# A change to a kernel

A Trainium2 kernel in raw Bass. Each change is traced through the code before it is run; then its result is given, and at the end why.

## The inputs

From the reference program:

~~~python
D_MODEL = 1024
BATCH = 1
SEQ = 1024
DEPTH = 1
HEAD_DIM = 64
N_HEADS = 4
BRANCH_W = N_HEADS * HEAD_DIM
N_BRANCH = 4
Q_BLOCK = 128
CMP_BLOCK = 32
SEL_BLOCK = 64
SEL_TOPK = 16
NSA_WINDOW = 512
SWA_WINDOW = 128
SWA_KV_HEADS = 2
RET_CHUNK = 128
RMS_EPS = 1e-6
LN_EPS = 1e-5
NEG_INF = -1e30
TINY = 1e-30
FORCED_SCORE = 1e4
IN_WIDTHS = (
    BRANCH_W, 6 * HEAD_DIM, 3 * N_HEADS, BRANCH_W,
    BRANCH_W, SWA_KV_HEADS * HEAD_DIM, SWA_KV_HEADS * HEAD_DIM, BRANCH_W,
    BRANCH_W, BRANCH_W, BRANCH_W, BRANCH_W,
    BRANCH_W, BRANCH_W, BRANCH_W, BRANCH_W,
)
IN_W = sum(IN_WIDTHS)
IN_OFFSETS = tuple(int(v) for v in np.cumsum(IN_WIDTHS)[:-1])
D_MIX = D_MODEL
D_CONF = D_MIX // 4
D_ATT = D_MIX // 4
D_SC = D_MIX // 4
D_POOL = D_MIX - D_CONF - D_ATT - D_SC
N_ATT_HEADS = D_ATT // HEAD_DIM
CONF_KERNEL = 31
SC_KERNEL = 3
POOL_WINDOWS = (2, 4, 8, 16)
N_POOL_GROUPS = len(POOL_WINDOWS)
POOL_GROUP_DIM = D_POOL // N_POOL_GROUPS
D_FF = 4 * D_MODEL
def setup_inputs(seed=0):
    out = dict(first_inputs(seed))
    for name, value in second_inputs(seed + 1).items():
        if name != "x":
            out[name + "_2"] = value
    return out
def setup_inputs(seed=0):
    import zlib
    import numpy as np
    out = dict(_drawn_inputs(seed))
    spreads = {}
    factors = {'b_ada': 3.53,
     'norm_g': 3.641,
     'cmp_pos': 8.0,
     'sink': 200.0,
     'b_forget_2': 8.0,
     'conf_ln_g_2': 3.643,
     'conf_ln_b_2': 21.35,
     'pool_scale_2': 2.775,
     'g_ple_pre_2': 5.764}
    for name, (base, spread) in spreads.items():
        noise = np.random.default_rng([zlib.crc32(name.encode()), seed]).standard_normal(out[name].shape)
        drawn = base * np.exp(spread * noise) if base else spread * noise
        out[name] = jnp.asarray(drawn.astype(out[name].dtype))
    for name, factor in factors.items():
        out[name] = (out[name] * factor).astype(out[name].dtype)
    return out
~~~

## The kernel

This version passes the check below. Parts that the changes do not touch are left out, as marked.

~~~python
from contextlib import ExitStack
import numpy as np
import concourse.bass as bass
from concourse import mybir
ALU = mybir.AluOpType
ACT = mybir.ActivationFunctionType
F32 = mybir.dt.float32
F32R = mybir.dt.float32r
BF16 = mybir.dt.bfloat16
I32 = mybir.dt.int32
AX = mybir.AxisListType.X
P = 128
S = 1024
D = 1024
NC = D // P
NB = S // P
H = 4
DH = 64
BW = H * DH
HALF = 512
FF = 4 * D
NCMP = S // 32
TINY = 1e-30
NEG = -1e30
SLOPES = [2.0 ** (-8.0 * (h + 1) / H) for h in range(H)]
QSCALE = DH ** -0.5
BRANCHES = "DBCA"
NPROJ = {"D": ["v0", "v1", "t0", "t1", "q0", "q1", "k0", "k1"],
         "B": ["v0", "q0", "q1", "k0", "k1"],
         "C": ["v0", "v1", "q0", "q1", "k0", "k1"],
         "A": ["v0", "g1", "q0", "q1", "cmp", "k0", "k1"],
         "E": ["cb0", "ca0", "cb1", "ca1", "v0", "f", "q0", "k0", "v1", "q1", "k1"]}
NGATE = 3 * H
NEIGHTH = 8
UPS = FF // P // NEIGHTH
def list_blocks():
    blocks = []
    def proj(br):
        for name in NPROJ[br]:
            blocks.append(("F", br + name))
    def merge(br):
        for n in range(2):
            blocks.append(("F", br + "z%d" % n))
        for n in range(NC):
            blocks.append(("M", br + "m%d" % n))
# ... lines 46 to 62 left out
BLOCKS = list_blocks()
INDEX = {name: b for b, (_, name) in enumerate(BLOCKS)}
BLOCK_LEN = [{"F": 8 * P, "M": 10 * P, "D": 8 * P}[kind] for kind, _ in BLOCKS]
BLOCK_OFF = [P * int(v) for v in np.cumsum([0] + BLOCK_LEN)]
PARTS = {"F": 8, "M": 10, "D": 8}
def dense_part_events(names):
    return [("dense", INDEX[n], part) for n in names for part in range(PARTS[BLOCKS[INDEX[n]][0]])]
def last_part(ev):
    return ev[2] == PARTS[BLOCKS[ev[1]][0]] - 1
def weight(ev):
    if ev[0] == "soft":
        u, first, n = ev[1:]
        return 1.5 + sum(0.5 * unit(v)[4] for v in (u, u - 2) if first <= v < first + n)
    if ev[0] == "stick" and ev[1] < NSTICK:
        return 1.0 + (HALF - stick_q0(ev[1])) / P
    return 5.0 if ev[0] == "pause" else 2.0
NTAPS_EARLY = 28
def spread(dense, steps):
    total = sum(weight(ev) for ev in steps)
    out, done, passed = [], 0, 0.0
    for n, ev in enumerate(dense):
        out.append(ev)
        while done < len(steps) and passed + weight(steps[done]) / 2 <= (n + 1) * total / len(dense):
            passed += weight(steps[done])
            out.append(steps[done])
            done += 1
    return out + steps[done:]
def unit(u):
    ph, r = ("SWA", "SEL", "WIN", "FGT")[u // 32], u % 32
    if ph == "FGT":
        h, i = r // NB, r % NB
    else:
        h, i = 2 * (r // 16) + r % 2, r % 16 // 2
    lo = {"SWA": max(0, i - 1), "SEL": 0, "WIN": max(0, i - 4), "FGT": 0}[ph]
    return ph, h, i, lo, i + 1 - lo
KTILE = [{"SWA": unit(u)[1] // 2, "SEL": 0, "WIN": 1, "FGT": unit(u)[1] // 2}[unit(u)[0]] for u in range(128)]
KSPLITS = [u for u in range(128) if u == 0 or (unit(u)[0], KTILE[u]) != (unit(u - 1)[0], KTILE[u - 1])]
QKEY = [(unit(u)[0], unit(u)[1] // 2, unit(u)[2]) for u in range(128)]
QFIRST = [u for u in range(128) if u == 0 or QKEY[u] != QKEY[u - 1]]
QLAST = [u - 1 for u in QFIRST[1:]] + [127]
QID = [int(np.searchsorted(QFIRST, u, side="right")) - 1 for u in range(128)]
def batches(u):
    return -(-unit(u)[4] // 4)
FAC_STEPS = [2 if unit(u)[0] == "FGT" else 3 for u in range(128)]
FAC_END = [int(v) for v in np.cumsum(FAC_STEPS)]
BATCH_END = [int(v) for v in np.cumsum([batches(u) for u in range(128)])]
NRET, NSTICK, NSWA, NSEL, NWIN, NFGT = NB, H * 12, 32, 32, 32, 32
U_SWA, U_SEL, U_WIN, U_FGT = 0, 32, 64, 96
STICK = [(h, half, j) for h in range(H) for half in range(2) for j in range(4 * half + 3, -1, -1)]
STICK_DIAG = [j * P >= half * HALF for _, half, j in STICK]
DIAG_COUNT = [int(v) for v in np.cumsum(STICK_DIAG)]
def stick_q0(s):
    _, half, j = STICK[s]
    return max(0, j * P - half * HALF)
def soft_events(first, n):
    out = []
    for u in range(first, first + n + 3):
        if u < first + n and u in KSPLITS:
            out.append(("ksplit", u))
        out.append(("soft", u, first, n))
    return out
def proj_events(br):
    out, late = [], []
    for name in NPROJ[br]:
        out += dense_part_events([br + name]) + late
        late = [("turn", br + name)] if name[0] in "vtg" else []
    return out + late
def list_timeline():
    def merge_names(br):
        return [br + "m%d" % n for n in range(NC)]
    def z_events(br):
        ev = dense_part_events([br + "z0", br + "z1"])
        return ev + [("ytrans", br, 0), ("ytrans", br, 1)]
    tl = [("norm1",)]
    proj = proj_events("D")
    middle = proj.index(("dense", INDEX["Dk0"], 0))
    tl += proj[:middle] + [("gate_mod",)] + proj[middle:]
    ret = [("ret", n) for n in range(NB + 1)] + [("retnorm",)]
    tl += spread(proj_events("B"), ret)
    tl += z_events("D")
    tl += spread(dense_part_events(merge_names("D")), soft_events(U_SWA, NSWA))
    tl += proj_events("C")
    tl += z_events("B")
    tl += spread(dense_part_events(merge_names("B")), [("stick", s) for s in range(NSTICK + 3)])
    tl += proj_events("A")
    tl += z_events("C")
    tl += spread(dense_part_events(merge_names("C")),
                 [ev for s in range(5) for ev in (("cmp", s), ("pause",), ("pause",))]
                 + soft_events(U_SEL, NSEL + NWIN))
    tl += z_events("A")
    tl += dense_part_events(merge_names("A"))
    tl += [("split_merged",)]
    tl += dense_part_events("o%d" % n for n in range(NC))
    tl += [("norm2",)]
    proj = proj_events("E") + dense_part_events("E" + n for n in ("sh0", "sc0", "sb0", "sh1", "sc1", "sb1"))
    taps = proj.index(("dense", INDEX["Eca1"], PARTS["F"] - 1)) + 1
    soft = proj.index(("dense", INDEX["Ek0"], PARTS["F"] - 1)) + 1
    conv = [("conv", t, k) for t in range(2) for k in range(31)]
    steps = [("fprep", 0)] + soft_events(U_FGT, NFGT)
    rest = spread(proj[soft:], steps)
    after = PARTS["F"]
    tl += proj[:after] + [("x1",)] + proj[after:taps] + spread(proj[taps:soft], conv[:NTAPS_EARLY]) + spread(rest, conv[NTAPS_EARLY:])
    tl += spread(dense_part_events(["Ep0", "Ep1"])[:-2], [("conf", n) for n in range(5)])
    tl += dense_part_events(["Ep1"])[-2:]
    tl += [("mix",)]
    tl += dense_part_events("x%d" % n for n in range(NC))
    tl += [("norm3",)]
    for e in range(NEIGHTH):
        tl += dense_part_events("u%d_%d" % (e, n) for n in range(UPS))
        tl += dense_part_events("d%d_%d" % (e, n) for n in range(NC // 2))
    tl += [("norm4",)]
    tl += dense_part_events("g%d" % n for n in range(NC))
    tl += [("norm5",)]
    return tl
TIMELINE = list_timeline()
# ... lines 178 to 195 left out
TILE = number_tiles()
def last_tile(b):
    kind, name = BLOCKS[b]
    return TILE[name] + (1 if kind in "MD" else 0)
def table_layout():
    at, out = 0, {}
    for name, n in [("dist", S), ("ident", P), ("strict", P), ("tri", P), ("negones", P), ("ones", P),
                    ("up", P), ("low", P), ("cdist", NB * NCMP), ("cmask", NB * NCMP), ("gc", 2),
                    ("eps6", 1), ("eps5", 1), ("invw", 2), ("invc", 32)]:
        out[name] = (at, n)
        at += n
    return out, at
TABLES, NTABLE = table_layout()
VECS = {}
# ... lines 210 to 216 left out
NVEC = _at
RET_TABLE = 4 * P + 2 * P + 2 * P
CMP_W2 = 3 * DH
def build(nc, xT, pT, wstream, wada, vecs, tables, rtables, cw1, cw2, wpw, wpool, out):
    with ExitStack() as ctx:
        base = 16512
        K = 256
        def at(name, kib, shape, dt=F32):
            return nc.alloc_sbuf_tensor_at(name, shape, dt, offset=base + int(kib * 1024))
        def psum(name, shape):
            return ctx.enter_context(nc.psum_tensor(name, shape, F32))
        def sem(name):
            return ctx.enter_context(nc.semaphore(name))
# ... lines 230 to 260 left out
        brk = at("brk", 169, [P, 2, S])
        brv = at("brv", 177, [P, 2, NB, P])
        dq = at("dq", 64, [P, 2, S])
        dk = at("dk", 72, [P, 2, S])
# ... lines 265 to 275 left out
        zs = [at("zs%d" % i, 186 + 4 * i, [P, S]) for i in range(2)]
# ... lines 277 to 286 left out
        def small(name, shape, dt=F32):
            n = int(np.prod(shape[1:])) * (2 if dt == BF16 else 4)
            t = at(name, small_at[0], shape, dt)
            small_at[0] += (n + 31) // 32 * 32 / 1024
            return t
# ... lines 292 to 317 left out
        def t_(name, a=0, n=None):
            o, w = TABLES[name]
            return tab[:, o + a:o + (w if n is None else a + n)]
        def v_(name, a=0, n=None):
            o, w = VECS[name]
            return vec[:, o + a:o + (w if n is None else a + n)]
        slot = [psum("slot%d" % i, [P, S]) for i in range(2)]
# ... lines 325 to 329 left out
        res_dram = nc.dram_tensor("res_dram", [P, NC, S], F32, kind="Internal").ap()
# ... lines 331 to 335 left out
        x_lo2, pq_done, pq_used, tq_done, tq_added, n2_t, res_odd, turned = (
            sem(n) for n in ("x_lo2", "pq_done", "pq_used", "tq_done", "tq_added", "n2_t", "res_odd", "turned"))
        w_hi, w_lo, tile_done = sem("w_hi"), sem("w_lo"), sem("tile_done")
        slot_free = [sem("slot_free0"), sem("slot_free1")]
# ... lines 340 to 354 left out
            sem("c_%s" % n) for n in ("pos", "h", "hs", "kv", "kvs", "s", "sb", "e", "p", "t", "tb", "o", "y"))
        f_x, f_abs, f_log, f_c, f_ct, f_ci, f_bc, f_cb = (
            sem("f_%s" % n) for n in ("x", "abs", "log", "c", "ct", "ci", "bc", "cb"))
        conf_done, m_mean, m_cent, m_sq, m_var, m_std, m_hat, m_silu, m_pw, m_pool, m_pool_in, sc_done, pl_in, pl_done = (
            sem(n) for n in ("conf_done", "m_mean", "m_cent", "m_sq", "m_var", "m_std", "m_hat", "m_silu", "m_pw",
                             "m_pool", "m_pool_in", "sc_done", "pl_in", "pl_done"))
        pe_order = sem("pe_order")
        kh_done, kl_done, qh_done, ql_done, ada_acc, s_fac = (
            sem(n) for n in ("kh_done", "kl_done", "qh_done", "ql_done", "ada_acc", "s_fac"))
        nrow, m_rstd, m_row, x_shifted = (sem(n) for n in ("nrow", "m_rstd", "m_row", "x_shifted"))
        res_added, t_ready, napplied, mix_src, m_pw_in = (
            sem(n) for n in ("res_added", "t_ready", "napplied", "mix_src", "m_pw_in"))
        nblocks = len(BLOCKS)
        def wait_evacuated(eng, name, extra=0):
            g = TILE[name] + extra
            eng.wait_ge(slot_free[g % 2], g // 2 + 1)
        def wait_tile(eng, g):
            eng.wait_ge(tile_done, g + 1)
        def wait_split(eng, v, k):
            eng.wait_ge(x_lo if k % 2 else x_lo2, 4 * v + k // 2 + 1)
        def wait_all_split(eng, v):
            wait_split(eng, v, 6)
            wait_split(eng, v, 7)
        def wait_residual(eng, k, n):
            eng.wait_ge(res_odd if n % 2 else res_added, 4 * k + n // 2 + 1)
        NROW = {1: 1, 2: 2, 3: 3, 5: 4, 7: 5}
        def sum_banks(k):
            return [ps6[:], ps7[:]] if k else psb
        LAST_USE = {1: last_tile(INDEX["Am7"]), 2: last_tile(INDEX["o7"]), 3: last_tile(INDEX["Ep1"]),
                    4: last_tile(INDEX["x7"]), 5: last_tile(INDEX["u%d_%d" % (NEIGHTH - 1, UPS - 1)])}
        def operand_version(name):
            if name[0] in "DBCA":
                return 0
            return {"o": 1, "E": 2, "x": 3, "u": 4, "g": 5}[name[0]]
        def flat(t):
            a = t[:]
            return a.rearrange("p a b -> p (a b)") if len(a.shape) == 3 else a
# ... lines 392 to 396 left out
        def query_ids(u, first, count):
            ids = [QID[v] for v in ((u, u + 1) if u == first else (u + 1,)) if v < first + count and v in QFIRST]
            return ids
        def q_parts(m):
            ring = qpf if QKEY[QFIRST[m]][0] == "FGT" else qp
            return ring[:, m % 2, 0, :], ring[:, m % 2, 1, :]
        block = ctx.enter_context(nc.Block())
        @block.sync
        def _(sp):
# ... lines 406 to 414 left out
            def load_weights(b):
                if b >= 1:
                    sp.wait_ge(w_lo, b)
                n = BLOCK_LEN[b]
                src = wstream[BLOCK_OFF[b]:BLOCK_OFF[b] + P * n].rearrange("(p n) -> p n", p=P)
                sp.dma_start(raw[:, 0:n], src).then_inc(raw_in, 16)
# ... lines 421 to 424 left out
            for ev in TIMELINE:
# ... lines 426 to 443 left out
                elif ev[0] == "dense" and ev[2] == 0 and BLOCKS[ev[1]][1] == "x1":
                    sp.wait_ge(res_out, 16 * NC)
                    wait_tile(sp, TILE["yE1"])
                    wait_all_split(sp, 3)
                    sp.wait_ge(m_pool, 2)
                    for n in range(NC):
                        sp.dma_start(res[:, n, :], res_dram[:, n, :]).then_inc(res_in, 16)
                elif ev[0] == "norm4":
                    wait_tile(sp, last_tile(INDEX["d%d_%d" % (NEIGHTH - 1, NC // 2 - 1)]))
                    for n in range(2):
                        sp.dma_start(zs2[n][:], pT[:, n, :]).then_inc(p_in, 16)
# ... lines 455 to 460 left out
        def _(pe):
            mm_ = nc.tensor.matmul
            order = [0]
            def ordered(ins):
                order[0] += 1
                ins.then_inc(pe_order, 1)
                pe.wait_ge(pe_order, order[0])
            def wait_slot(g):
                if g >= 2:
                    pe.wait_ge(slot_free[g % 2], g // 2)
            def three(outs, k_w, k_x, b, hi, lo, first, last):
                for j, (w, x) in enumerate(((whi, hi), (whi, lo), (wlo, hi))):
                    for half in range(2):
                        o = mm_(outs[:, half * HALF:(half + 1) * HALF], w[b % 2][:, k_w, :],
                                x[:, k_x, half * HALF:(half + 1) * HALF],
                                start=first and j == 0, stop=last and j == 2)
                return o
            def dense(b, part):
                kind, name = BLOCKS[b]
                g = TILE[name]
# ... lines 481 to 515 left out
                        for half in range(2):
                            o = mm_(slot[(g + t) % 2][:, half * HALF:(half + 1) * HALF], w[:, kc, t, :],
                                    x[:, kc, half * HALF:(half + 1) * HALF],
                                    start=kc == 0 and j == 0, stop=kc == 3 and j == 2)
                    if kc == 3:
                        o.then_inc(tile_done, 1)
            def turn(name):
                g = TILE["turned " + name]
                rows = NGATE if name[1] == "g" else P
                z = zs[int(name[2])]
                wait_evacuated(pe, name)
                wait_slot(g)
                for tb in range(NB):
                    o = nc.tensor.transpose(slot[g % 2][:, tb * rows:(tb + 1) * rows], z[0:rows, tb * P:(tb + 1) * P],
                                            t_("ident")[0:rows, 0:rows])
                o.then_inc(tile_done, 1)
            def ytrans(g, n):
                wait_slot(g)
                for tb in range(NB):
                    o = nc.tensor.transpose(slot[g % 2][:, tb * P:(tb + 1) * P], ytok[:, tb, n * P:(n + 1) * P],
                                            t_("ident"))
                o.then_inc(tile_done, 1)
            def square_sums(place, src, first, last):
                for tb in range(NB):
                    o = mm_(ps7[:, place * NB + tb:place * NB + tb + 1], src[:, tb * P:(tb + 1) * P],
                            t_("ones", 0, 1), start=first and tb == 0, stop=last and tb == NB - 1,
                            skip_group_check=True)
                return o
            def column_sum(k, acc, added, n, place=0):
                pe.wait_ge(added, n)
                if place == 0:
                    pe.wait_ge(nstd, k)
                square_sums(place, acc, place == 0, True).then_inc(nsum, 1)
            def chunk_sums(k, j):
                if k:
                    pe.wait_ge(nstd, k)
                for n in range(NC):
                    pe.wait_ge(pq_done, 8 * j + n + 1)
                    for half in range(2):
                        o = mm_(sum_banks(k)[half], t_("ones"), sbuf[n % 2][:, half * HALF:(half + 1) * HALF],
                                start=n == 0, stop=n == 7)
                    if n < 7:
                        o.then_inc(pq_used, 1)
                o.then_inc(nsum, 1)
            def broadcast(k, place=0):
                pe.wait_ge(nrstd, k + 1)
                pe.wait_ge(napplied, k)
                for tb in range(NB):
                    o = mm_(ps4[:, tb * P:(tb + 1) * P], rrms[:, place, tb:tb + 1].to_broadcast([P, P]),
                            t_("ident"), start=True, stop=True)
                o.then_inc(nrow, 1)
            def retention(n):
                if n < NB:
                    if n == 0:
                        wait_evacuated(pe, "turned Dt1")
                        wait_evacuated(pe, "Dk1")
                        wait_evacuated(pe, "Dk0")
                        pe.wait_ge(mod_done, 2)
                    if n >= 2:
                        pe.wait_ge(r_st, n - 1)
                    for h in (0, 2, 1, 3):
                        if h == 1:
                            ordered(o)
                        r0 = DH * (h % 2)
                        o = mm_(psb[n % 2][:, h * P:(h + 1) * P], dk[r0:r0 + DH, h // 2, n * P:(n + 1) * P],
                                dq[r0:r0 + DH, h // 2, n * P:(n + 1) * P], start=True, stop=True)
# ... lines 582 to 609 left out
            def transposes(m, bi):
                nb = unit(m)[4]
                done = BATCH_END[m] - batches(m) + bi
                if done >= 1:
                    pe.wait_ge(s_ptsb, done)
                for c in range(4 * bi, min(nb, 4 * bi + 4)):
                    o = nc.tensor.transpose(ps6[:, (c - 4 * bi) * P:(c - 4 * bi + 1) * P],
                                            sring[m % 3][:, c * P:(c + 1) * P], t_("ident"))
                o.then_inc(s_pt, 1)
            def soft(u, first, count):
                m = u - 3
                if first <= m < first + count:
                    ph, h, i, lo, nb = unit(m)
                    pe.wait_ge(s_ptsb, BATCH_END[m])
                    if m in (U_FGT, U_FGT + NFGT // 2):
                        wait_evacuated(pe, "turned Ev%d" % (h // 2))
                    if m >= 1:
                        pe.wait_ge(s_norm, m)
# ... lines 628 to 638 left out
                m = u - 2
                if first <= m < first + count:
                    pe.wait_ge(s_exp, m + 1)
                    transposes(m, 0)
                if u < first + count:
                    ph, h, i, lo, nb = unit(u)
                    if u == first:
                        if ph == "SWA":
                            wait_evacuated(pe, "turned Bv0")
                            wait_evacuated(pe, "Bk1")
                            pe.wait_ge(masks_done, 1)
                            pe.wait_ge(ret_done, 1)
                        elif ph == "SEL":
                            pe.wait_ge(c_y, 4)
                        elif ph == "FGT":
                            wait_evacuated(pe, "Ef")
                    if u >= 1:
                        pe.wait_ge(s_biased, u)
                    r0 = DH * (h % 2)
# ... lines 658 to 677 left out
            def stick(s):
                if s < NSTICK:
# ... lines 680 to 682 left out
                    if s == 0:
                        wait_evacuated(pe, "Ck1")
                        wait_evacuated(pe, "Ck0")
                        wait_evacuated(pe, "turned Cv1")
                        pe.wait_ge(s_norm, NSWA)
                    if s >= 3:
# ... lines 689 to 771 left out
            def forget_prep(s):
                if s == 0:
                    pe.wait_ge(f_c, 1)
                    for tb in range(NB):
                        o = nc.tensor.transpose(ps7[:, tb * 4:tb * 4 + 4], ct[0:4, tb * P:(tb + 1) * P],
                                                t_("ident")[0:4, 0:4])
                    o.then_inc(f_ct, 1)
            pe.wait_ge(small_in, 32)
            def modulation(t):
                pe.wait_ge(ada_acc, {1: 1, 0: 2, 2: 3}[t])
                for n in range(NC):
                    o = mm_(ps6[:, 8 * t + n:8 * t + n + 1], ada_sum[t][:, n * P:(n + 1) * P], t_("ones", 0, 1),
                            start=True, stop=True)
                return o
# ... lines 786 to 889 left out
        def _(act):
            def split_weights(b):
                act.wait_ge(raw_in, 16 * (b + 1))
                if b >= 2:
                    wait_tile(act, last_tile(b - 2))
                n = BLOCK_LEN[b]
                nc.scalar.activation(flat(whi[b % 2])[:, 0:n], raw[:, 0:n], ACT.Copy).then_inc(w_hi, 1)
            def split_wide(k, src):
                nc.scalar.activation(xhi[:, k, :], src, ACT.Copy).then_inc(x_hi, 1)
            def square(k, j, n, src):
                if n == 0:
                    act.wait_ge(nsum, k)
                if n >= 3:
                    act.wait_ge(sq_added, 7 * j + n - 2)
                dst = pbuf[0] if n == 0 else sbuf[n % 2]
                nc.scalar.activation(dst[:], src, ACT.Square).then_inc(sq_done, 1)
            def chunk_square(j, n, src):
                if n < 2 and j:
                    act.wait_ge(nsum, (0, 4, 6)[j])
                if n >= 2:
                    act.wait_ge(pq_used, 7 * j + n - 1)
                nc.scalar.activation(sbuf[n % 2][:], src, ACT.Square).then_inc(pq_done, 1)
# ... lines 912 to 919 left out
                if k:
                    act.wait_ge(napplied, k)
                for half in range(2):
                    ins = nc.scalar.activation(pbuf[1][:, half * HALF:(half + 1) * HALF], sum_banks(k)[half],
                                               ACT.Sqrt, bias=t_("eps6"), scale=1.0 / D)
                ins.then_inc(nstd, 1)
            def evacuate(b):
                kind, name = BLOCKS[b]
                g = TILE[name]
                if name[0] in "DBCAE" and name[1] in "qk" and name[2:] in ("0", "1"):
                    wait_tile(act, g)
                    t = int(name[2])
                    q = name[1] == "q"
                    dst = ((dq if q else dk) if name[0] == "D" else (brq if q else brk))[:, t, :]
                    nc.scalar.activation(dst, slot[g % 2][:], ACT.Copy,
                                         scale=QSCALE if q else 1.0).then_inc(slot_free[g % 2], 1)
                elif name == "Acmp":
                    wait_tile(act, g)
                    nc.scalar.activation(acmp[:], slot[g % 2][:], ACT.Copy).then_inc(slot_free[g % 2], 1)
                elif name[0] in "DBCAE" and name[1] in "vtg":
                    br, t = name[0], int(name[2])
                    rows = NGATE if name[1] == "g" else P
                    wait_tile(act, g)
                    if name[1] == "t":
                        wait_tile(act, TILE["turned Dv%d" % t])
                    elif br == "B":
                        wait_tile(act, TILE["turned Dt%d" % t])
                    elif br == "C" and t == 0:
                        wait_evacuated(act, "Dm7", 1)
                    elif br == "C":
                        act.wait_ge(s_scores, NSWA)
                    elif br == "A" and t == 0:
                        act.wait_ge(sum_done, 8)
                    elif br == "A":
                        act.wait_ge(y_lo, 4)
                    elif br == "E" and t == 0:
# ... lines 956 to 958 left out
                    nc.scalar.activation(zs[t][0:rows, :], slot[g % 2][0:rows, :],
                                         ACT.Sigmoid if name[1] == "g" else ACT.Copy).then_inc(slot_free[g % 2], 1)
                elif name[0] in "DBCA" and name[1] == "z":
                    r, t = BRANCHES.index(name[0]), int(name[2])
                    wait_tile(act, g)
                    if r < 3:
                        wait_tile(act, TILE["turned " + ("Bv0", "Cv%d" % t, "Av0" if t == 0 else "Ag1")[r]])
                    elif t == 0:
                        act.wait_ge(sum_done, 8 * (r - 1))
                    else:
                        act.wait_ge(s_scores, U_FGT)
                    nc.scalar.activation(zs[t][:], slot[g % 2][:], ACT.Silu).then_inc(slot_free[g % 2], 1)
                elif name[0] in "DBCA" and name[1] == "m":
                    r, n = BRANCHES.index(name[0]), int(name[2])
# ... lines 973 to 977 left out
                    else:
                        act.wait_ge(sum_done, 8 * (r - 1) + n)
                    nc.scalar.activation(zs[0][:], slot[g % 2][:], ACT.Sigmoid).then_inc(slot_free[g % 2], 1)
                elif name[0] == "o":
                    wait_evacuated(act, name)
# ... lines 983 to 988 left out
                elif name == "Ef":
                    wait_tile(act, g)
                    nc.scalar.activation(ct[0:4, :], slot[g % 2][0:4, :], ACT.Identity, bias=v_("bf")[0:4, :]
                                         ).then_inc(slot_free[g % 2], 1)
                    act.wait_ge(f_abs, 1)
                    nc.scalar.activation(cb[0:4, :], cb[0:4, :], ACT.Exp, scale=-1.0).then_inc(act_chain, 1)
                    act.wait_ge(act_chain, NSTICK + 1)
                    nc.scalar.activation(cb[0:4, :], cb[0:4, :], ACT.Ln, bias=1.0).then_inc(f_log, 1)
                elif name in ("Ecb0", "Ecb1", "Esh0", "Esh1"):
# ... lines 998 to 1002 left out
                    if name == "Esh0":
                        wait_tile(act, TILE["turned Ev1"])
                    if name == "Esh1":
                        wait_evacuated(act, "Esc0")
                    z, f = (zs[0], ACT.Sigmoid) if name[1] == "c" else (zs[1], ACT.Copy)
                    nc.scalar.activation(z[:], slot[g % 2][:], f).then_inc(slot_free[g % 2], 1)
                elif name in ("Ep0", "Ep1"):
                    wait_tile(act, g)
                    if name == "Ep1":
                        wait_evacuated(act, "Esb1")
                    nc.scalar.activation((sx if name == "Ep0" else su)[:], slot[g % 2][:], ACT.Copy
                                         ).then_inc(slot_free[g % 2], 1)
                elif name[0] == "x":
                    n = int(name[1])
                    wait_tile(act, g)
                    if n == 0:
                        wait_all_split(act, 3)
                    nc.scalar.activation(mm[:, n, :], slot[g % 2][:], ACT.Copy).then_inc(slot_free[g % 2], 1)
                    wait_evacuated(act, name)
                    square(3, 1, n, mm[:, n, :])
                elif name[0] == "u":
                    e, n = (int(v) for v in name[1:].split("_"))
                    if e and n == 0:
                        wait_tile(act, last_tile(INDEX["d%d_%d" % (e - 1, NC // 2 - 1)]))
                    act.wait_ge(u_src, UPS * e + n + 1)
                    nc.scalar.activation(uhi[:, n, :], tbuf[n % 2][:], ACT.Copy).then_inc(u_hi, 1)
                elif name[0] == "d":
                    e, m = (int(v) for v in name[1:].split("_"))
                    for t in range(2):
# ... lines 1032 to 1037 left out
                        if e == 0:
                            wait_tile(act, gg)
                            nc.scalar.activation(mm[:, n, :], slot[gg % 2][:], ACT.Copy
                                                 ).then_inc(slot_free[gg % 2], 1)
                elif name[0] == "g":
                    n = int(name[1])
# ... lines 1044 to 1046 left out
                    else:
                        wait_evacuated(act, "g%d" % (n - 2), 1)
                    nc.scalar.activation(zs2[n % 2][:], slot[g % 2][:], ACT.Sigmoid).then_inc(slot_free[g % 2], 1)
                    wait_evacuated(act, name, 1)
                    square(7, 3, n, mm[:, n, :])
# ... lines 1052 to 1093 left out
            for ev in TIMELINE:
# ... lines 1095 to 1099 left out
                elif ev[0] == "ytrans":
                    br, n = ev[1], ev[2]
                    r = BRANCHES.index(br)
                    wait_evacuated(act, "y%s%d" % (br, n))
                    if r:
                        wait_tile(act, last_tile(INDEX[BRANCHES[r - 1] + "m7"]))
                    nc.scalar.activation(yhi[:, n, :], zs[n][:], ACT.Copy).then_inc(y_hi, 1)
                elif ev[0] == "retnorm":
                    act.wait_ge(r_var, 1)
                    nc.scalar.activation(st32[:, 2, :], st32[:, 1, :], ACT.Sqrt, bias=t_("eps5"),
                                         scale=1.0 / DH).then_inc(r_sq, 1)
                elif ev[0] == "soft":
                    if ev[2] == U_FGT and ev[1] < U_FGT + NFGT and unit(ev[1])[2] == 0:
                        h = unit(ev[1])[1]
                        act.wait_ge(f_bc, h + 1)
                        nc.scalar.activation(cb[:], ps4[:], ACT.Copy).then_inc(f_cb, 1)
                    for m in query_ids(*ev[1:]):
                        ph, t, i = QKEY[QFIRST[m]]
                        wait_evacuated(act, {"SWA": "B", "FGT": "E"}.get(ph, "A") + "q%d" % t)
                        if m >= 2:
                            act.wait_ge(s_scores, QLAST[m - 2] + 1)
                        nc.scalar.activation(q_parts(m)[0], brq[:, t, i * P:(i + 1) * P], ACT.Copy
                                             ).then_inc(qh_done, 1)
                    soft(ev[1], ev[2], ev[3])
                elif ev[0] == "ksplit":
                    u = ev[1]
                    ph, t = unit(u)[0], KTILE[u]
                    wait_evacuated(act, {"SWA": "B", "FGT": "E"}.get(ph, "A") + "k%d" % t)
                    if ph == "FGT":
                        act.wait_ge(res_out, 16 * NC)
                    else:
                        act.wait_ge(y_lo, 2 if ph == "SWA" else 6)
                    if u:
                        act.wait_ge(s_scores, u)
                    nc.scalar.activation((khif if ph == "FGT" else khi)[:], brk[:, t, :], ACT.Copy
                                         ).then_inc(kh_done, 1)
                elif ev[0] == "stick":
                    stick(ev[1])
                elif ev[0] == "cmp":
                    if ev[1] == 1:
                        act.wait_ge(c_h, 1)
# ... lines 1141 to 1144 left out
                        act.wait_ge(c_kv, 1)
                        nc.scalar.activation(kct[:], ps6[:, 0:NCMP], ACT.Copy).then_inc(c_kvs, 1)
                        nc.scalar.activation(vc4[:], ps7[:, 0:DH], ACT.Copy).then_inc(c_kvs, 1)
                    elif ev[1] == 2:
                        act.wait_ge(c_sb, 1)
# ... lines 1150 to 1155 left out
                elif ev[0] == "fprep":
                    act.wait_ge(f_ct, 1)
                    nc.scalar.activation(flat(ci), ps7[:, 0:4 * NB], ACT.Copy).then_inc(f_ci, 1)
                elif ev[0] == "norm1":
                    std(0)
# ... lines 1161 to 1185 left out
                elif ev[0] in ("norm3", "norm4"):
# ... lines 1187 to 1199 left out
                    if k == 5:
                        act.wait_ge(p_in, 32)
                        for n in range(2):
                            nc.scalar.activation(yhi[:, n, :], zs2[n][:], ACT.Copy).then_inc(y_hi, 1)
                elif ev[0] == "norm5":
                    std(7)
# ... lines 1206 to 1227 left out
        def _(pool):
            tt = nc.gpsimd.tensor_tensor
            def split_weights(b):
                n = BLOCK_LEN[b]
                pool.wait_ge(w_hi, b + 1)
                tt(flat(wlo[b % 2])[:, 0:n], raw[:, 0:n], flat(whi[b % 2])[:, 0:n].bitcast(F32),
                   ALU.subtract).then_inc(w_lo, 1)
            def split_wide(v, pos, k, src):
                if pos % 2:
                    pool.wait_ge(x_hi, 8 * v + pos + 1)
                    tt(xlo[:, k, :], src, xhi[:, k, :].bitcast(F32), ALU.subtract).then_inc(x_lo, 1)
            def add_square(j, n):
                if n:
                    pool.wait_ge(sq_done, 8 * j + n + 1)
                    if n > 1:
                        pool.wait_ge(sq_added, 7 * j + n - 1)
                    tt(pbuf[0][:], pbuf[0][:], sbuf[n % 2][:], ALU.add).then_inc(sq_added, 1)
            def split_narrow(n, src):
                pool.wait_ge(y_hi, n + 1)
                tt(ylo[:, n % 2, :], src, yhi[:, n % 2, :].bitcast(F32), ALU.subtract).then_inc(y_lo, 1)
            def add_residual(k):
                for n in range(1, NC, 2):
                    pool.wait_ge(t_ready, 8 * k + n + 1)
                    if k == 0:
                        pool.wait_ge(res_in, 16 * NC)
                    tt(res[:, n, :], res[:, n, :], mm[:, n, :], ALU.add).then_inc(res_odd, 1)
            chain = [0]
            def link(ins):
                chain[0] += 1
                ins.then_inc(pool_chain, 1)
                pool.wait_ge(pool_chain, chain[0])
# ... lines 1259 to 1274 left out
            for ev in TIMELINE:
                if ev[0] == "dense":
# ... lines 1277 to 1279 left out
                    if last_part(ev):
                        if name[0] in "BCA" and name[1] == "m":
                            r, n = BRANCHES.index(name[0]), int(name[2])
                            wait_evacuated(pool, name, 1)
                            tt(mm[:, n, :], mm[:, n, :], zs[0][:], ALU.add).then_inc(sum_done, 1)
                        elif name[0] == "o":
                            n = int(name[1])
# ... lines 1287 to 1376 left out
        def _(dve):
            v = nc.vector
            chain = [0]
            def link(ins):
                chain[0] += 1
                ins.then_inc(dve_chain, 1)
                dve.wait_ge(dve_chain, chain[0])
            def rstd(k):
                dve.wait_ge(nstd, k + 1)
                if k in NROW:
                    v.reciprocal(rrms[:, 0, :], rms[:, 0, :]).then_inc(nrstd, 1)
                    dve.wait_ge(nrow, NROW[k])
                    return ps4[:]
                v.reciprocal(pbuf[1][:], pbuf[1][:]).then_inc(nrstd, 1)
                dve.wait_ge(nrstd, k + 1)
                return pbuf[1][:]
            def scaled(dst, src, g, row, s_):
                v.scalar_tensor_tensor(out=dst, in0=src, scalar=g, in1=row, op0=ALU.mult, op1=ALU.mult
                                       ).then_inc(s_, 1)
            def add_residual(k, j, post):
                row = rstd(k)
                if j == 0:
                    dve.wait_ge(res_in, 16 * NC)
                for n in range(NC):
                    scaled(mm[:, n, :], mm[:, n, :], v_(post, n, 1), row, t_ready)
                    if n % 2 == 0:
                        dve.wait_ge(t_ready, 8 * j + n + 1)
                        v.tensor_tensor(res[:, n, :], res[:, n, :], mm[:, n, :], ALU.add).then_inc(res_added, 1)
            def applied(k, s_, n):
                dve.wait_ge(s_, n)
                if k:
                    dve.wait_ge(napplied, k)
                v.tensor_copy(token[:, 0:1], token[:, 1:2]).then_inc(napplied, 1)
            def copy_out(name, dst, extra=0):
                g = TILE[name] + extra
                wait_tile(dve, g)
                v.tensor_copy(dst, slot[g % 2][:]).then_inc(slot_free[g % 2], 1)
            def evacuate(b):
                kind, name = BLOCKS[b]
# ... lines 1416 to 1517 left out
            def turn(name):
                g, t = TILE["turned " + name], int(name[2])
                wait_tile(dve, g)
                if name[1] == "v":
                    dst = (dv if name[0] == "D" else brv)[:, t, :, :].rearrange("p b n -> p (b n)")
                    ins = v.tensor_copy(dst, slot[g % 2][:])
                elif name[1] == "t":
                    dve.wait_ge(rtab_in, 16)
                    ins = v.tensor_tensor(dt_[:, t, :, :], slot[g % 2][:].rearrange("p (b n) -> p b n", b=NB),
                                          zt[:, t, :].unsqueeze(1).to_broadcast([P, NB, P]), ALU.mult)
                else:
                    ins = v.tensor_copy(flat(gates), slot[g % 2][:, 0:NB * NGATE])
                ins.then_inc(slot_free[g % 2], 1)
            def split_wide(v_, pos, k, src):
                if pos % 2 == 0:
                    dve.wait_ge(x_hi, 8 * v_ + pos + 1)
                    v.tensor_tensor(xlo[:, k, :], src, xhi[:, k, :].bitcast(F32), ALU.subtract).then_inc(x_lo2, 1)
# ... lines 1535 to 1593 left out
            def stick(s):
# ... lines 1595 to 1613 left out
                if s >= 3 and STICK[s - 3][1:] == (1, 0):
                    h = STICK[s - 3][0]
                    dve.wait_ge(k_o, s - 2)
                    if h == 0:
                        wait_tile(dve, TILE["yB1"])
                    v.tensor_copy(ytok[:, :, h * DH:(h + 1) * DH],
                                  ps7[:].rearrange("p (b d) -> p b d", b=NB)).then_inc(k_y, 1)
# ... lines 1621 to 1650 left out
                def wide_(a):
                    return a.unsqueeze(2).to_broadcast([P, 32, DH])
# ... lines 1653 to 1661 left out
            def compress(s):
# ... lines 1663 to 1669 left out
                    def wide_(a):
                        return a.unsqueeze(2).to_broadcast([P, 32, NCMP])
# ... lines 1672 to 1686 left out
                elif s == 4:
                    wait_evacuated(dve, "turned Ag1")
                    wait_tile(dve, TILE["yC1"])
                    for h in range(H):
                        dve.wait_ge(c_o, h + 1)
# ... lines 1692 to 1722 left out
            for ev in TIMELINE:
# ... lines 1724 to 1726 left out
                elif ev[0] == "ytrans":
                    br, n = ev[1], ev[2]
                    g = TILE["y%s%d" % (br, n)]
                    wait_tile(dve, g)
                    wait_evacuated(dve, "%sz%d" % (br, n))
                    v.tensor_tensor(zs[n][:], slot[g % 2][:], zs[n][:], ALU.mult).then_inc(slot_free[g % 2], 1)
                elif ev[0] == "turn":
                    turn(ev[1])
# ... lines 1735 to 1743 left out
                elif ev[0] == "ksplit":
                    u = ev[1]
                    dve.wait_ge(kh_done, KSPLITS.index(u) + 1)
                    v.tensor_tensor(brkl[:, KTILE[u], :], brk[:, KTILE[u], :],
                                    (khif if u >= U_FGT else khi)[:].bitcast(F32), ALU.subtract
# ... lines 1749 to 1825 left out
                elif ev[0] == "mix":
                    split_wide(3, 0, 4, scy[:, 0, :])
                    split_wide(3, 2, 0, cu[:, 0, :])
                    for t in range(2):
                        g = TILE["yE%d" % t]
                        wait_tile(dve, g)
                        v.tensor_copy(pbuf[t][:], slot[g % 2][:]).then_inc(slot_free[g % 2], 1)
                        wait_evacuated(dve, "yE%d" % t)
                        v.tensor_copy(token[:, 0:1], token[:, 1:2]).then_inc(mix_src, 1)
# ... lines 1835 to 1863 left out
    def put(name, value):
        o, w = TABLES[name]
        t[:, o:o + w] = value
# ... lines 1867 to 1893 left out
    r[:, 4 * P:6 * P] = np.exp(lg[head][:, :, None] * (np.arange(P)[None, None, :] + 1)).reshape(P, 2 * P)
    f = np.arange(2 * P)[None, :]
    r[:, 6 * P:8 * P] = np.exp(lg[f // DH] * (P - 1 - p))
    return t, r
def pack_weights(inp):
    w1, w2 = inp["w_in"][0], inp["w_in_2"][0]
    wm, wb, wo = inp["w_merge"][0], inp["w_br"][0], inp["w_out"][0]
    bi = {"A": 0, "B": 1, "C": 2, "D": 3}
    start = {"Aq": 0, "Acmp": 256, "Az": 652, "Bq": 908, "Bv": 1292, "Bz": 1420,
             "Cq": 1676, "Ck": 1932, "Cv": 2188, "Cz": 2444, "Dq": 2700, "Dk": 2956, "Dt": 2956, "Dv": 3212,
             "Dz": 3468, "Eca": 0, "Ecb": 256, "Eq": 512, "Ek": 768, "Ev": 1024, "Ef": 1280, "Esh": 1284,
             "Esb": 1540, "Esc": 1796, "Ep": 2052}
    def chunks(w):
        return np.asarray(w).reshape(-1, P, w.shape[1]).transpose(1, 0, 2).reshape(P, -1)
    def twice(w):
        return np.concatenate([w, w], 1)
    out = []
    for kind, name in BLOCKS:
        if name == "Ak0":
            blk = chunks(twice(w1[:, 384:448]))
        elif name == "Ak1":
            blk = chunks(twice(w1[:, 512:576]))
        elif name == "Av0":
            blk = chunks(np.concatenate([w1[:, 448:512], w1[:, 576:640]], 1))
        elif name == "Ag1":
            blk = chunks(w1[:, 640:640 + P])
        elif name in ("Bk0", "Bk1"):
            o = 1164 + DH * int(name[2])
            blk = chunks(twice(w1[:, o:o + DH]))
        elif kind == "M":
            m = int(name[-1])
            cols = slice(m * P, (m + 1) * P)
            if name[0] == "g":
                blk = np.concatenate([chunks(inp["w_ple_gate_2"][0][:, cols]),
                                      chunks(inp["w_ple_proj_2"][0][:, cols])], 1)
            else:
                blk = np.concatenate([chunks(wm[bi[name[0]]][:, cols]), chunks(wb[bi[name[0]]][:, cols])], 1)
        elif name[0] in "ox":
# ... lines 1932 to 1949 left out
    def put(name, value):
        o, w = VECS[name]
        v[:, o:o + w] = value
    def cols(a):
        return np.asarray(a).reshape(-1, P).T
# ... lines 1955 to 1972 left out
def kernel(**inputs):
# ... lines 1974 to 1977 left out
    w1, w2 = inp["cmp_w1"][0], inp["cmp_w2"][0]
# ... lines 1979 to 1997 left out
    args = [nc.dram_tensor(k, a.shape, F32, kind="ExternalInput").ap() for k, a in arrays.items()]
    args.append(nc.dram_tensor("outT", (P, NC, S), F32, kind="ExternalOutput").ap())
# ... lines 2000 to 2004 left out
~~~

## The check

Each version is built for the chip and then run in the instruction-level simulator with its race detector on. The run must end, and the outputs must be finite and agree with the reference within bounds. A version can fail by a data race, a semaphore race, a deadlock, NaN or inf, wrong values, a read of memory that it has not written, or a refusal by the build. The simulator fills memory that was never written with NaN and refuses most reads of bytes that still belong to an earlier tile.

## Change 1, to the kernel above

~~~diff
--- before.py
+++ after.py
@@ -25,10 +25,10 @@
 SLOPES = [2.0 ** (-8.0 * (h + 1) / H) for h in range(H)]
 QSCALE = DH ** -0.5
 BRANCHES = "DBCA"
-NPROJ = {"D": ["v0", "v1", "t0", "t1", "q0", "q1", "k0", "k1"],
-         "B": ["v0", "q0", "q1", "k0", "k1"],
+NPROJ = {"D": ["v0", "v1", "k0", "k1", "q0", "q1"],
+         "B": ["v0", "q0", "q1", "k0"],
          "C": ["v0", "v1", "q0", "q1", "k0", "k1"],
-         "A": ["v0", "g1", "q0", "q1", "cmp", "k0", "k1"],
+         "A": ["v0", "g1", "q0", "q1", "cmp", "k0"],
          "E": ["cb0", "ca0", "cb1", "ca1", "v0", "f", "q0", "k0", "v1", "q1", "k1"]}
 NGATE = 3 * H
 NEIGHTH = 8
@@ -125,7 +125,10 @@
     out, late = [], []
     for name in NPROJ[br]:
         out += dense_part_events([br + name]) + late
-        late = [("turn", br + name)] if name[0] in "vtg" else []
+        if name[0] in "vg":
+            late = [("turn", br + name)]
+        else:
+            late = [("turn", "Dt" + name[1])] if br == "D" and name[0] == "k" else []
     return out + late
 def list_timeline():
     def merge_names(br):
@@ -135,7 +138,7 @@
         return ev + [("ytrans", br, 0), ("ytrans", br, 1)]
     tl = [("norm1",)]
     proj = proj_events("D")
-    middle = proj.index(("dense", INDEX["Dk0"], 0))
+    middle = proj.index(("dense", INDEX["Dq1"], 0))
     tl += proj[:middle] + [("gate_mod",)] + proj[middle:]
     ret = [("ret", n) for n in range(NB + 1)] + [("retnorm",)]
     tl += spread(proj_events("B"), ret)
@@ -361,6 +364,7 @@
         pe_order = sem("pe_order")
         kh_done, kl_done, qh_done, ql_done, ada_acc, s_fac = (
             sem(n) for n in ("kh_done", "kl_done", "qh_done", "ql_done", "ada_acc", "s_fac"))
+        k_mirrored = sem("k_mirrored")
         nrow, m_rstd, m_row, x_shifted = (sem(n) for n in ("nrow", "m_rstd", "m_row", "x_shifted"))
         res_added, t_ready, napplied, mix_src, m_pw_in = (
             sem(n) for n in ("res_added", "t_ready", "napplied", "mix_src", "m_pw_in"))
@@ -522,8 +526,12 @@
             def turn(name):
                 g = TILE["turned " + name]
                 rows = NGATE if name[1] == "g" else P
-                z = zs[int(name[2])]
-                wait_evacuated(pe, name)
+                if name[1] == "t":
+                    z = dk[:, int(name[2]), :]
+                    wait_evacuated(pe, "Dk" + name[2])
+                else:
+                    z = zs[int(name[2])][:]
+                    wait_evacuated(pe, name)
                 wait_slot(g)
                 for tb in range(NB):
                     o = nc.tensor.transpose(slot[g % 2][:, tb * rows:(tb + 1) * rows], z[0:rows, tb * P:(tb + 1) * P],
@@ -568,8 +576,8 @@
                 if n < NB:
                     if n == 0:
                         wait_evacuated(pe, "turned Dt1")
-                        wait_evacuated(pe, "Dk1")
-                        wait_evacuated(pe, "Dk0")
+                        wait_evacuated(pe, "Dq0")
+                        wait_evacuated(pe, "Dq1")
                         pe.wait_ge(mod_done, 2)
                     if n >= 2:
                         pe.wait_ge(r_st, n - 1)
@@ -645,7 +653,6 @@
                     if u == first:
                         if ph == "SWA":
                             wait_evacuated(pe, "turned Bv0")
-                            wait_evacuated(pe, "Bk1")
                             pe.wait_ge(masks_done, 1)
                             pe.wait_ge(ret_done, 1)
                         elif ph == "SEL":
@@ -926,7 +933,14 @@
             def evacuate(b):
                 kind, name = BLOCKS[b]
                 g = TILE[name]
-                if name[0] in "DBCAE" and name[1] in "qk" and name[2:] in ("0", "1"):
+                if name in ("Bk0", "Ak0"):
+                    wait_tile(act, g)
+                    nc.scalar.activation(brk[0:DH, 0, :], slot[g % 2][0:DH, :], ACT.Copy)
+                    nc.scalar.activation(brk[DH:P, 1, :], slot[g % 2][DH:P, :], ACT.Copy).then_inc(slot_free[g % 2], 1)
+                    wait_evacuated(act, name)
+                    act.dma_start(brk[DH:P, 0, :], brk[0:DH, 0, :]).then_inc(k_mirrored, 16)
+                    act.dma_start(brk[0:DH, 1, :], brk[DH:P, 1, :]).then_inc(k_mirrored, 16)
+                elif name[0] in "DBCAE" and name[1] in "qk" and name[2:] in ("0", "1"):
                     wait_tile(act, g)
                     t = int(name[2])
                     q = name[1] == "q"
@@ -936,14 +950,12 @@
                 elif name == "Acmp":
                     wait_tile(act, g)
                     nc.scalar.activation(acmp[:], slot[g % 2][:], ACT.Copy).then_inc(slot_free[g % 2], 1)
-                elif name[0] in "DBCAE" and name[1] in "vtg":
+                elif name[0] in "DBCAE" and name[1] in "vg":
                     br, t = name[0], int(name[2])
                     rows = NGATE if name[1] == "g" else P
                     wait_tile(act, g)
-                    if name[1] == "t":
+                    if br == "B":
                         wait_tile(act, TILE["turned Dv%d" % t])
-                    elif br == "B":
-                        wait_tile(act, TILE["turned Dt%d" % t])
                     elif br == "C" and t == 0:
                         wait_evacuated(act, "Dm7", 1)
                     elif br == "C":
@@ -1124,10 +1136,11 @@
                 elif ev[0] == "ksplit":
                     u = ev[1]
                     ph, t = unit(u)[0], KTILE[u]
-                    wait_evacuated(act, {"SWA": "B", "FGT": "E"}.get(ph, "A") + "k%d" % t)
                     if ph == "FGT":
+                        wait_evacuated(act, "Ek%d" % t)
                         act.wait_ge(res_out, 16 * NC)
                     else:
+                        act.wait_ge(k_mirrored, 32 if ph == "SWA" else 64)
                         act.wait_ge(y_lo, 2 if ph == "SWA" else 6)
                     if u:
                         act.wait_ge(s_scores, u)
@@ -1900,26 +1913,21 @@
     wm, wb, wo = inp["w_merge"][0], inp["w_br"][0], inp["w_out"][0]
     bi = {"A": 0, "B": 1, "C": 2, "D": 3}
     start = {"Aq": 0, "Acmp": 256, "Az": 652, "Bq": 908, "Bv": 1292, "Bz": 1420,
-             "Cq": 1676, "Ck": 1932, "Cv": 2188, "Cz": 2444, "Dq": 2700, "Dk": 2956, "Dt": 2956, "Dv": 3212,
+             "Cq": 1676, "Ck": 1932, "Cv": 2188, "Cz": 2444, "Dq": 2700, "Dk": 2956, "Dv": 3212,
              "Dz": 3468, "Eca": 0, "Ecb": 256, "Eq": 512, "Ek": 768, "Ev": 1024, "Ef": 1280, "Esh": 1284,
              "Esb": 1540, "Esc": 1796, "Ep": 2052}
     def chunks(w):
         return np.asarray(w).reshape(-1, P, w.shape[1]).transpose(1, 0, 2).reshape(P, -1)
-    def twice(w):
-        return np.concatenate([w, w], 1)
     out = []
     for kind, name in BLOCKS:
         if name == "Ak0":
-            blk = chunks(twice(w1[:, 384:448]))
-        elif name == "Ak1":
-            blk = chunks(twice(w1[:, 512:576]))
+            blk = chunks(np.concatenate([w1[:, 384:448], w1[:, 512:576]], 1))
         elif name == "Av0":
             blk = chunks(np.concatenate([w1[:, 448:512], w1[:, 576:640]], 1))
         elif name == "Ag1":
             blk = chunks(w1[:, 640:640 + P])
-        elif name in ("Bk0", "Bk1"):
-            o = 1164 + DH * int(name[2])
-            blk = chunks(twice(w1[:, o:o + DH]))
+        elif name == "Bk0":
+            blk = chunks(w1[:, 1164:1164 + P])
         elif kind == "M":
             m = int(name[-1])
             cols = slice(m * P, (m + 1) * P)
~~~

### Trace

1. Hunks in order.
 - `NPROJ`: D becomes v0, v1, k0, k1, q0, q1 (t0 and t1 gone); B loses k1; A loses k1.
 - `proj_events`: after a D k block, `("turn", "Dt"+n)` is queued as `late`.
 - `middle`: gate_mod moves to before Dq1.
 - A new semaphore `k_mirrored` is added.
 - PE `turn`: names with "t" transpose `dk[:, t, :]` instead of `zs[t]`, and wait for Dk's evacuation.
 - PE `retention`: the waits for Dk1 and Dk0 become Dq0 and Dq1.
 - PE `soft`: the Bk1 wait is removed.
 - ACT `evacuate`: Bk0 and Ak0 write two diagonal halves of `brk`, then two ACT DMAs fill the other halves, each adding 16 to `k_mirrored`.
 - ACT `evacuate`, "vg": the t case is removed, and Bv0 waits on "turned Dv0".
 - ACT `ksplit`: SWA, SEL and WIN wait on `k_mirrored` 32 or 64.
 - `pack_weights`: the Bk0 and Ak0 blocks hold two distinct 64-column halves.

2. D timeline by hand: v0; v1, turn Dv0; k0, turn Dv1; k1, turn Dt0; q0, turn Dt1; gate_mod; q1. PE's turn Dt0 runs `wait_evacuated(pe, "Dk0")`. ACT evacuates Dk0 at its own event, which needs only Dk0's tile, and PE has issued that tile earlier. Turn Dt1 follows q0 and needs Dk1 evacuated. No cycle appears among these lines. `late` after q0 is empty, so neither turn is lost. For B, C, A and E the k blocks give an empty `late`, as before.

3. Does the transpose of `dk` give what `zs` gave? The old `start` has "Dk" and "Dt" both at 2956, so the weights were the same. `dk` is written with `scale=QSCALE if q else 1.0`, which is 1.0 for k, and it is F32 like `zs`. `z[0:rows, ...]` with rows 128 slices the AP `dk[:, t, :]` to [128,128]. DVE's `turn` with name[1] "t" still multiplies by `zt` into `dt_`. Values match.

4. `number_tiles` is left out. The name "turned Dt0" is still asked for by `TILE["turned " + name]` on PE and DVE, and the timeline still holds that turn event. How the function lists tiles is not shown.

5. Retention's first trip: it reads `dk`, `dq`, and the turned v and t data. Dq0 and Dq1 are waited by name. Dk is covered because PE itself waited for Dk0 and Dk1 in the two turns, earlier in its own stream. `dt_` is covered by "turned Dt1". Closed.

6. `zs` reuse. `zs[0]` is written at Dv0, read by turn Dv0, then written at Bv0. The new wait is `wait_tile(act, TILE["turned Dv%d" % t])`, exactly that reader. `zs[1]` is next written at Dz1, after a wait on "turned Bv0", which PE issues after turn Dv1. PE matmuls complete in program order per the Trainium skill's TensorE page, so turn Dv1 has finished reading. Closed.

7. `dk` is now written at D positions 3 and 4 instead of 7 and 8. `dk` spans 72 to 80 KiB from base. Could an earlier tenant, such as an adaLN buffer read by gate_mod, still be live there? PE's `modulation` reads `ada_sum[t]`, and gate_mod used to stand before Dk0 while it now comes after Dk1. The addresses of `ada_sum` and the wada staging buffer are among the left-out lines, as is `ada_products`. The printed lines show no overlap, so the question stays open as a risk. gate_mod coming one block earlier has the same gap: `pe.wait_ge(ada_acc, ...)` depends on unseen producers.

8. Bk0 evacuation. The first activation, [0:64] of tile 0, has no increment; the second, [64:128] of tile 1, increments slot_free. Is the first complete when the DMA reads it? ACT is strict FIFO per the Trainium skill's PSUM page, and `wait_evacuated(act, name)` waits for the second activation's completion. The first, of the same length, precedes it, so both have landed. Each activation reads and writes at the same start partition (0 or 64), and each reads both PSUM banks of an F32 slot, as the whole-slot copy did. slot_free rises once per tile, so the counts are intact. Closed.

9. DMA ranges. DMA 1 reads brk[0:64, 0] and writes brk[64:128, 0]. DMA 2 reads brk[64:128, 1] and writes brk[0:64, 1]. The four quarters are disjoint, so the unordered pair cannot collide. Both are SBUF to SBUF and F32 to F32, with no cast, and are issued from ACT, so HWDGE is legal. There are 64 rows of 4 KiB, far from 65,535 descriptors. Partitions sit in dim 0.

10. `k_mirrored` counts: B gives 2 × 16 = 32. The SWA ksplit waits for 32, the full sum, so partial increments from the two DMAs cannot satisfy it early. The A pair is issued on ACT after the SWA ksplit's wait in the same stream, so no A increment can fill it. SEL and WIN wait for 64, which again needs all four transfers complete. Closed.

11. Who reads `brk` afterwards? ACT's ksplit copies `brk[:, t, :]` into `khi` after the wait. DVE's `brkl` waits `kh_done`, which follows that ACT wait and so inherits it. PE's dropped Bk1 wait guarded nothing that the k split does not produce later; PE's waits on the k halves are in left-out `soft` lines. FGT still waits on Ek. The first SWA read therefore has every quarter written.

12. Overwrites. Ck0 and Ck1 write `brk` on ACT after its 32 wait, so the B DMAs have landed. Their reads by DVE's SWA ksplit precede ACT's `act.wait_ge(s_scores, NSWA)` at Cv1 through the score chain (partly unseen, and unchanged). Ak0 now writes tile 1 one block earlier than Ak1 did. ACT first waits for Ak0's tile, which PE issues after the whole stick sequence, so PE's stick reads are done. The DMA writes come later still. Ek0 comes after ACT's 64 wait. Tile 1 at Bk0 is also one block earlier, and no printed tensor other than `brk` occupies 173 to 177 KiB. Closed on the printed lines.

13. Weights. Bk0 is columns 1164 to 1291, two heads: rows 0–63 are head 0 and go to tile 0; rows 64–127 are head 1 and go to tile 1. After mirroring both tiles hold their head twice, as `twice` gave. Ak0 holds 384:448 (SEL, KTILE 0) and 512:576 (WIN, KTILE 1). Each block is 128 columns wide, matching F. With Dt gone, its `start` entry and `twice` have no printed user. Block lengths, offsets and w_hi/w_lo counts all derive from `BLOCKS`.

14. Weighing. The riskiest new access is the DMA-filled half of `brk`, closed by `act.wait_ge(k_mirrored, 32 if ph == "SWA" else 64)` and `kh_done`. The residual risk is the earlier `dk` write and the moved gate_mod against unseen adaLN buffers, which would be a data race first. The printed lines show no fault, so the forecast is a pass.

Verdict before the run: it passes the check (chance of passing: 75 in 100).

### Result

The version passed the check. It also gave the right result on a Trainium2 chip.

## Why change 1 passed

A near version failed with a data race:

~~~text
RaceCondition: Single-core race (core 0)
WRITE(dq_91) without proper synchronization with prior op READ(dq_91) which is PE instruction #374, but this WRITE is only synchronized with PE instructions through #360.
Prior Instruction I-984 :  PE Matmult out=[dt.float32@ps4_set+256:[[1024, 128], [1, 128]]] in=[dt.float32@dq_91_set+1024:[[2048, 64], [1, 128]], dt.float32@dk_92_set+1024:[[2048, 64], [1, 128]]] start_tensor_calc=True stop_tensor_calc=True tile_size=(64, 128) tile_position=(0, 0)  update:S[pe_order]++1
[cut]
~~~

From that version to this one:

~~~diff
--- before.py
+++ after.py
@@ -577,6 +577,6 @@
                     if n == 0:
                         wait_evacuated(pe, "turned Dt1")
-                        wait_evacuated(pe, "Dk1")
-                        wait_evacuated(pe, "Dk0")
+                        wait_evacuated(pe, "Dq0")
+                        wait_evacuated(pe, "Dq1")
                         pe.wait_ge(mod_done, 2)
                     if n >= 2:
~~~

The change moves q behind k in D: `"D": ["v0", "v1", "k0", "k1", "q0", "q1"]`. In the old order the waits on Dk1 and Dk0 also covered `dq`, because ACT evacuated q before k. In the new order Dq1 is evacuated last, and retention's first trip reads `dq[r0:r0 + DH, h // 2, n * P:(n + 1) * P]`. The line that keeps this right is `wait_evacuated(pe, "Dq1")`, with `wait_evacuated(pe, "Dq0")` before it.

The near version still waited for Dk1 and Dk0. Its message names a PE read at `dq_91_set+1024` over 64 partitions, writing `ps4_set+256`. With n = 0 and h = 2 the code gives just this: column 2·128 = 256, `h // 2` = 1, element offset 1024. That half of `dq` is what Dq1's evacuation writes. The write was ordered only with PE instructions through #360, while the read is #374. The writer is likely Dq1's ACT copy, since the message names only its tensor.

Both `dk` halves stay covered, because the PE turns of Dt0 and Dt1 wait for them earlier. The rule comes from the code and the message: a reader's waits must cover the last producer, in the new order, of each buffer it reads. The new `brk` halves are held by `act.wait_ge(k_mirrored, 32 if ph == "SWA" else 64)`.

The trace in hindsight. The forecast was right. Step 5 decided it: it names Dq0 and Dq1 as waited and shows `dk` covered by PE's own turns. Step 14 ranked the mirrored `brk` halves as riskiest; the near version broke at `dq` instead. Step 8 takes the first activation's landing from strict FIFO order, which the PSUM page states for the queue; the run and the chip result agree with it but do not make it a general rule. Steps 4, 7, 11 and 12 rested partly on left-out lines. The pass settles step 4's "turned Dt0" tiles, and no conflict was reported for step 7's earlier `dk` write and moved gate_mod.

To carry over. When projection blocks on one engine are reordered, find every wait that covered several buffers through its position as the last block, and retarget it to the new last producer. Check separately that buffers whose named waits are dropped are covered by an earlier wait in the reader's own stream.
